# A change to a kernel

A Trainium2 kernel in Tile for eight cores. Each change is traced through the code before it is run; then its result is given, and at the end why.

## The inputs

From the reference program:

~~~python
D_MODEL = 1024
BATCH = 1
SEQ = 1024
DEPTH = 2
N_META = 16
D_MIX = 1024
FOURIER_HEADS = 4
FOURIER_HEAD_DIM = 64
D_FOURIER = FOURIER_HEADS * FOURIER_HEAD_DIM
POOL_WINDOWS = (2, 4, 8, 16)
N_POOL_GROUPS = 4
POOL_GROUP_DIM = 64
D_POOL = N_POOL_GROUPS * POOL_GROUP_DIM
MLA_HEADS = 4
QK_NOPE_DIM = 128
QK_ROPE_DIM = 64
V_HEAD_DIM = 128
D_ATTN = MLA_HEADS * V_HEAD_DIM
Q_LORA_RANK = 384
KV_LORA_RANK = 256
ROPE_THETA = 10000.0
QUERY_BLOCK = 128
NORM_EPS = 1e-6
IN_SIZES = (D_FOURIER, D_FOURIER, D_POOL, D_POOL, Q_LORA_RANK, KV_LORA_RANK, QK_ROPE_DIM, D_ATTN)
D_IN = 2 * D_FOURIER + 2 * D_POOL + Q_LORA_RANK + KV_LORA_RANK + QK_ROPE_DIM + D_ATTN
kernel_name = "hymba_fnet_pool_mla_encoder"
_drawn_inputs = setup_float32
def setup_float32(seed: int = 0) -> dict:
    key = jax.random.key(0)
    ks = jax.random.split(key, 13)
    f32 = jnp.float32
    nrm = lambda k, shape, fan: jax.random.normal(k, shape, f32) * (fan ** -0.5)
    return {
        "x": jax.random.normal(ks[0], (BATCH, SEQ, D_MODEL), f32),
        "meta_tokens": jax.random.normal(ks[1], (N_META, D_MODEL), f32),
        "norm_w": 1.0 + 0.02 * jax.random.normal(ks[2], (DEPTH, D_MODEL), f32),
        "w_in": nrm(ks[3], (DEPTH, D_MODEL, D_IN), D_MODEL),
        "fourier_w": nrm(ks[4], (DEPTH, FOURIER_HEADS, FOURIER_HEAD_DIM, FOURIER_HEAD_DIM), FOURIER_HEAD_DIM),
        "pool_w": nrm(ks[5], (DEPTH, N_POOL_GROUPS, POOL_GROUP_DIM, POOL_GROUP_DIM), POOL_GROUP_DIM),
        "pool_scale": 1.0 + 0.02 * jax.random.normal(ks[6], (DEPTH, D_POOL), f32),
        "q_norm_w": 1.0 + 0.02 * jax.random.normal(ks[7], (DEPTH, Q_LORA_RANK), f32),
        "w_uq": nrm(ks[8], (DEPTH, Q_LORA_RANK, MLA_HEADS * (QK_NOPE_DIM + QK_ROPE_DIM)), Q_LORA_RANK),
        "kv_norm_w": 1.0 + 0.02 * jax.random.normal(ks[9], (DEPTH, KV_LORA_RANK), f32),
        "w_ukv": nrm(ks[10], (DEPTH, KV_LORA_RANK, MLA_HEADS * (QK_NOPE_DIM + V_HEAD_DIM)), KV_LORA_RANK),
        "w_out": nrm(ks[11], (DEPTH, D_MIX, D_MODEL), D_MIX),
        "final_norm_w": 1.0 + 0.02 * jax.random.normal(ks[12], (D_MODEL,), f32),
    }
def setup_float32(seed=0):
    import zlib
    import numpy as np
    out = dict(_drawn_inputs(seed))
    spreads = {}
    factors = {'norm_w': 4.224,
     'pool_scale': 7.785,
     'q_norm_w': 8.0,
     'kv_norm_w': 8.0,
     'final_norm_w': 2.888}
    for name, (base, spread) in spreads.items():
        noise = np.random.default_rng([zlib.crc32(name.encode()), seed]).standard_normal(out[name].shape)
        drawn = base * np.exp(spread * noise) if base else spread * noise
        out[name] = __import__('jax').numpy.asarray(drawn.astype(out[name].dtype))
    for name, factor in factors.items():
        out[name] = (out[name] * factor).astype(out[name].dtype)
    return out
def setup_inputs():
    return {k: jnp.asarray(v).astype(jnp.bfloat16) for k, v in setup_float32(0).items()}
~~~

## The kernel

This version passes the check below.

~~~python
import numpy as np
import concourse.bass as bass
from concourse import mybir
F16 = mybir.dt.float16
F32 = mybir.dt.float32
BF = mybir.dt.bfloat16
AF = mybir.ActivationFunctionType
ALU = mybir.AluOpType
AX = mybir.AxisListType.X
G8 = [list(range(8))]
P = 128
NM = 16
N1 = 144
L = 1040
KD = 8
EPS = 1e-6
SCALE = 192.0 ** -0.5
OUT_S = 8.0
H_S = 1.0 / 16.0
MR = P - NM
GRP = [(0, 1, 2), (3, 4, 5), (6, 7)]
def input_shard_spec():
    return {"x": (None, ("core_a", "core_b", "hbm"), None)}
def _tables():
    pos = np.arange(L)
    tab = np.zeros((8, P, 9, 2, N1), np.float64)
    cs = np.zeros((8, P, N1), np.float64)
    band = np.zeros((8, P, 4, 3, N1), np.float64)
    inv = 1.0 / (10000.0 ** (np.arange(0, 64, 2) / 64.0))
    full = np.zeros((4, L, L))
    for g, w in enumerate((2, 4, 8, 16)):
        for t in range(L):
            lo, hi = max(0, t - w // 2), min(L, t + w // 2)
            full[g, lo:hi, t] += 1.0 / (hi - lo)
            full[g, t, t] -= 1.0
    for c in range(8):
        own = np.concatenate([NM + 128 * c + np.arange(128), np.arange(NM)])
        for r in range(9):
            rows = NM + 128 * r + np.arange(128) if r < 8 else np.arange(NM)
            ang = 2 * np.pi * ((rows[:, None] * own[None]) % L) / L
            lo = 0 if r < 8 else MR
            tab[c, lo:, r, 0] = np.cos(ang) / 32.0
            tab[c, lo:, r, 1] = np.sin(ang) / 32.0
        a = own[None].astype(np.float64) * inv[:, None]
        cs[c, 0:32] = np.cos(a)
        cs[c, 32:64] = np.cos(a)
        cs[c, 64:96] = -np.sin(a)
        cs[c, 96:128] = np.sin(a)
        edge = np.concatenate([NM + 128 * r + np.r_[0:8, 120:128] for r in range(8)])
        for g in range(4):
            sub = full[g][:, own]
            band[c, :, g, 0] = sub[NM + 128 * c: NM + 128 * c + 128]
            e = sub[edge].copy()
            e[16 * c: 16 * c + 16] = 0.0
            e[0:16, 128:] = sub[edge[0:16], 128:]
            band[c, :, g, 1] = e
            band[c, MR:, g, 2] = sub[:NM]
            if c == 0:
                band[c, :, g, 1][0:16, 128:] = 0.0
            else:
                band[c, :, g, 0][:, 128:] = 0.0
    c64 = 2 * np.pi * ((np.arange(64)[:, None] * np.arange(64)[None]) % 64) / 64
    misc = np.zeros((P, 5, P), np.float64)
    misc[:, 0] = np.eye(P)
    for b in range(2):
        misc[64 * b:64 * b + 64, 1, 64 * b:64 * b + 64] = np.cos(c64)
        misc[64 * b:64 * b + 64, 2, 64 * b:64 * b + 64] = np.sin(c64)
    ii = np.arange(P)
    misc[:, 3] = (ii[:, None] % 64) == (ii[None] % 64)
    misc[:, 4] = 1.0
    h = np.float16
    return (tab.reshape(8 * P, 9 * 2 * N1).astype(h), cs.reshape(8 * P, N1).astype(np.float32),
            band.reshape(8 * P, 4 * 3 * N1).astype(h), misc.reshape(P, 5 * P).astype(h))
def kernel(tc, ins, outs):
    nc = tc.nc
    tab_np, cs_np, band_np, misc_np = _tables()
    tab_d = nc.inline_tensor(tab_np, name="dft_tab")
    cs_d = nc.inline_tensor(cs_np, name="rope_tab")
    band_d = nc.inline_tensor(band_np, name="band_tab")
    misc_d = nc.inline_tensor(misc_np, name="misc_tab")
    from contextlib import ExitStack
    with ExitStack() as es:
        es.enter_context(tc.manual_schedule(engines={mybir.EngineType.PE, mybir.EngineType.SP}))
        Body(es, tc, ins, outs, tab_d, cs_d, band_d, misc_d).run()
class Body:
    def __init__(self, es, tc, ins, outs, tab_d, cs_d, band_d, misc_d):
        self.tc, self.nc, self.ins, self.outs = tc, tc.nc, ins, outs
        self.tab_d, self.cs_d, self.band_d, self.misc_d = tab_d, cs_d, band_d, misc_d
        self.cp = es.enter_context(tc.sbuf_pool(name="const", bufs=1))
        self.wp = es.enter_context(tc.sbuf_pool(name="work", bufs=1))
        self.ap = es.enter_context(tc.sbuf_pool(name="attn", bufs=2))
        self.pA = es.enter_context(tc.psum_pool(name="pA", bufs=2))
        self.pB = es.enter_context(tc.psum_pool(name="pB", bufs=4))
    def psA(self, shape, dt=F32, name="A"):
        return self.pA.tile(shape, dt, name=name, tag="A")
    def psB(self, shape, dt=F32, name="B"):
        return self.pB.tile(shape, dt, name=name, tag="B")
    def gated(self, gate, dma):
        if gate is not None:
            self.tc.add_manual_dep(
                dma.ins, gate.ins.name,
                mybir.DependencyInfo(mybir.DependencyClass.Sync, mybir.DependencyReason.DATA),
                reason="keep the gather ahead of this load on the DMA queues")
        return dma
    CH = [(1408, 1728), (1024, 1408), (0, 256), (512, 768), (1728, 2240), (256, 512), (768, 1024)]
    def load_chunk(self, l, i, gate=None):
        nc = self.nc
        a, b = self.CH[i]
        wi = self.ins["w_in"][l].rearrange("(k p) c -> p k c", p=P)
        t = self.cp.tile([P, KD, b - a], BF, name=f"w_in{l}_{a}", tag=f"w_in_{a}")
        self.w_in[l][(a, b)] = t
        self.gated(gate, nc.sync.dma_start(out=t[:], in_=wi[:, :, a:b]))
    def w(self, l, a, n=P):
        for (lo, hi), t in self.w_in[l].items():
            if lo <= a and a + n <= hi:
                return t[:, :, a - lo:a - lo + n]
    def load_early(self, l):
        nc, cp, ins = self.nc, self.cp, self.ins
        self.load_chunk(l, 0)
        t = cp.tile([P, 2, 4, 256], BF, name=f"w_ukv{l}")
        self.w_ukv.append(t)
        nc.sync.dma_start(out=t[:], in_=ins["w_ukv"][l].rearrange("(k p) (h c) -> p k h c", p=P, h=4))
        self.load_chunk(l, 1)
        t = cp.tile([P, 3, 4, 192], BF, name=f"w_uq{l}")
        self.w_uq.append(t)
        nc.sync.dma_start(out=t[:], in_=ins["w_uq"][l].rearrange("(k p) (h c) -> p k h c", p=P, h=4))
        self.load_chunk(l, 2)
        self.load_chunk(l, 3)
    def load_late(self, l, gate):
        nc, cp, ins = self.nc, self.cp, self.ins
        pid = self.pid
        if l == 0:
            self.gated(gate, nc.sync.dma_start(out=self.tab[:], in_=self.tab_d[bass.ds(pid * P, P), :].rearrange("p (r c) -> p r c", r=9)))
        for i in (4, 5, 6):
            self.load_chunk(l, i, gate)
        for b in range(2):
            for nm, t in (("fourier_w", self.fw_raw[l]), ("pool_w", self.pw_bd[l])):
                src = ins[nm][l].rearrange("(j b) c d -> b c j d", b=2)
                self.gated(gate, nc.sync.dma_start(out=t[64 * b:64 * b + 64, :, 64 * b:64 * b + 64], in_=src[b]))
        if l == 0:
            self.gated(gate, nc.sync.dma_start(out=self.band[:], in_=self.band_d[bass.ds(pid * P, P), :].rearrange("p (g r c) -> p g r c", g=4, r=3)))
        t = cp.tile([P, KD, 1024], BF, name=f"w_out{l}")
        self.w_out.append(t)
        wo = ins["w_out"][l].rearrange("(k p) c -> p k c", p=P)
        self.gated(gate, nc.sync.dma_start(out=t[:, 0:4], in_=wo[:, 0:4]))
        self.gated(gate, nc.sync.dma_start(out=t[:, 4:8], in_=wo[:, 4:8]))
    def run(self):
        tc, nc, cp, wp, ap, ins = self.tc, self.nc, self.cp, self.wp, self.ap, self.ins
        self.w_in = [{}, {}]
        self.w_ukv, self.w_uq, self.w_out = [], [], []
        self.fw_raw = [cp.tile([P, 2, P], BF, name=f"fw{l}") for l in range(2)]
        self.pw_bd = [cp.tile([P, 2, P], BF, name=f"pw{l}") for l in range(2)]
        x_sb = cp.tile([P, 1024], BF, name="x_sb")
        m_sb = cp.tile([P, 1024], BF, name="m_sb")
        vec = cp.tile([32, P], BF, name="vec")
        self.misc = misc = cp.tile([P, 5, P], F16, name="misc")
        self.cs = cs = cp.tile([P, N1], F32, name="cs")
        self.tab = cp.tile([P, 9, 2 * N1], F16, name="tab")
        self.band = cp.tile([P, 4, 3, N1], F16, name="band")
        ones_bf = self.ones_bf = cp.tile([P, P], BF, name="ones_bf")
        nc.vector.memset(ones_bf[:], 1.0)
        nc.vector.memset(m_sb[:], 0.0)
        eps1 = self.eps1 = cp.tile([P, 1], F32, name="eps1")
        nc.gpsimd.memset(eps1[:], EPS * H_S * H_S)
        eps2 = cp.tile([P, 1], F32, name="eps2")
        nc.gpsimd.memset(eps2[:], EPS / (OUT_S * OUT_S))
        pid0 = nc.scalar.partition_id()
        nc.sync.dma_start(out=x_sb[:], in_=ins["x"][0])
        nc.scalar.dma_start(out=misc[:], in_=self.misc_d[:, :].rearrange("p (a b) -> p a b", a=5))
        nc.scalar.dma_start(out=m_sb[MR:P], in_=ins["meta_tokens"][:, :])
        nc.scalar.dma_start(out=vec[0:16], in_=ins["norm_w"][:, :].rearrange("l (k p) -> (l k) p", p=P))
        nc.scalar.dma_start(out=vec[16:22], in_=ins["q_norm_w"][:, :].rearrange("l (k p) -> (l k) p", p=P))
        nc.scalar.dma_start(out=vec[22:26], in_=ins["kv_norm_w"][:, :].rearrange("l (k p) -> (l k) p", p=P))
        nc.scalar.dma_start(out=vec[26:30], in_=ins["pool_scale"][:, :].rearrange("l (k p) -> (l k) p", p=P))
        nc.scalar.preload_act_table_set("natural_log_exp_and_others")
        nc.scalar.dma_start(out=cs[:], in_=self.cs_d[bass.ds(pid0 * P, P), :])
        self.load_early(0)
        self.pid = nc.sync.partition_id()
        for l in range(2):
            nc.gpsimd.memset(self.fw_raw[l][:], 0.0)
            nc.gpsimd.memset(self.pw_bd[l][:], 0.0)
        def warm(n):
            wt = self.psA([P, P], name="warm")
            for i in range(n):
                nc.tensor.matmul(wt[:], ones_bf[:], ones_bf[:], start=True, stop=True)
        warm(24)
        ident = self.ident = misc[:, 0, :]
        self.dup64 = misc[:, 3, :]
        identb = self.identb = cp.tile([P, P], BF, name="identb")
        nc.vector.tensor_copy(identb[:], ident)
        self.ident_h = ident_h = cp.tile([P, P], F16, name="ident_h")
        nc.gpsimd.tensor_scalar(ident_h[:], ident, 1.0 / (H_S * OUT_S), None, op0=ALU.mult)
        self.zeros = cp.tile([P, P], F16, name="zeros")
        nc.gpsimd.memset(self.zeros[:], 0.0)
        self.Pr = [cp.tile([P, 9 * P], F16, name=f"Pr{i}") for i in range(3)]
        for t in self.Pr:
            nc.gpsimd.memset(t[:, 1024:1024 + MR], 0.0)
        self.qmz = cp.tile([P, 4, P], F16, name="qmz")
        nc.gpsimd.memset(self.qmz[:], 0.0)
        self.qrm = cp.tile([P, P], F16, name="qrm")
        nc.gpsimd.memset(self.qrm[:], 0.0)
        pxs = []
        for g, ds in enumerate(GRP):
            px = self.psB([P, len(ds), N1], name="px")
            for j, d in enumerate(ds):
                nc.tensor.matmul(px[:, j, 0:P], x_sb[:, d * P:(d + 1) * P], identb[:], start=True, stop=True)
                nc.tensor.matmul(px[:, j, P:N1], m_sb[:, d * P:(d + 1) * P], identb[:, MR:P], start=True, stop=True)
            pxs.append(px)
        pv = self.psB([P, 32], BF, name="pv")
        nc.tensor.transpose(pv[:, :30], vec[:30, :], identb[:30, :30])
        vcol = cp.tile([P, 32], F32, name="vcol")
        nc.vector.tensor_copy(vcol[:, :30], pv[:, :30])
        self.qnw = [vcol[:, 16:19], vcol[:, 19:22]]
        self.kvnw = [vcol[:, 22:24], vcol[:, 24:26]]
        self.psc = cp.tile([P, 4], F32, name="psc")
        nc.vector.tensor_scalar(self.psc[:], vcol[:, 26:30], 1.0 / OUT_S, None, op0=ALU.mult)
        self.nw = [vcol[:, 0:8], vcol[:, 8:16]]
        self.hT, self.xnT, self.sqx = [], [], []
        self.new_stream(0)
        for g, ds in enumerate(GRP):
            self.norm_group(0, pxs[g], ds)
        warm(24)
        self.mix = []
        self.layer(0)
        self.layer(1)
        pf = self.pf
        fs = cp.tile([P, 4], F32, name="fs")
        o_sb = cp.tile([P, 1024], BF, name="o_sb")
        nc.scalar.activation(o_sb[:], pf[:], AF.Square, scale=1.0 / 32.0, accum_out=fs[:, 0:1])
        nc.scalar.activation(fs[:, 1:2], fs[:, 0:1], AF.Ln, bias=eps2[:])
        nc.scalar.activation(fs[:, 2:3], fs[:, 1:2], AF.Exp, scale=-0.5)
        for half in range(2):
            sl = slice(half * 512, half * 512 + 512)
            nc.vector.scalar_tensor_tensor(o_sb[:, sl], pf[:, sl], fs[:, 2:3], self.fnw[:, sl], op0=ALU.mult, op1=ALU.mult)
        gO = self.w_out[0]
        with tc.collective(replica_groups=G8, shared_outs=[gO[:]], sems=1) as cc:
            inc = cc.remote_dma_broadcast_einops(gO[:], o_sb[:], remote_sem=cc.sems[0], repeat="R p f -> S p R f")
            cc.wait_inc(cc.sems[0], inc, acquire=[gO[:]])
        nc.sync.dma_start(out=self.outs[0][0].rearrange("(r p) c -> p r c", p=P), in_=gO[:])
    def new_stream(self, l):
        cp = self.cp
        self.hT.append(cp.tile([P, KD, N1], F16, name=f"hT{l}"))
        self.xnT.append(cp.tile([P, KD, N1], F16, name=f"xnT{l}", tag="xnT"))
        self.sqx.append(cp.tile([P, KD, N1], BF, name=f"sqx{l}", tag="sqx"))
    def norm_group(self, l, ps, ds):
        nc = self.nc
        h, x, sq = self.hT[l], self.xnT[l], self.sqx[l]
        sl = slice(ds[0], ds[-1] + 1)
        if l == 0:
            nc.vector.tensor_scalar(h[:, sl, :], ps, H_S, None, op0=ALU.mult)
        else:
            nc.vector.scalar_tensor_tensor(h[:, sl, :], ps, OUT_S * H_S, self.hT[0][:, sl, :], op0=ALU.mult, op1=ALU.add)
        for d in ds:
            if d % 3 == 2:
                nc.scalar.activation(x[:, d, :], h[:, d, :], AF.Copy, scale=self.nw[l][:, d:d + 1])
            else:
                nc.vector.tensor_scalar(x[:, d, :], h[:, d, :], self.nw[l][:, d:d + 1], None, op0=ALU.mult)
        nc.scalar.activation(sq[:, sl, :], h[:, sl, :], AF.Square)
    def layer(self, l):
        tc, nc, cp, wp, ap = self.tc, self.nc, self.cp, self.wp, self.ap
        NQ = N1 if l == 0 else P
        X = self.xnT[l]
        w_ukv, w_uq = self.w_ukv[l], self.w_uq[l]
        misc, cs, ident, ones_bf = self.misc, self.cs, self.ident, self.ones_bf
        psA, psB = self.psA, self.psB
        def proj(ps, lhs, n):
            for k in range(KD):
                nc.tensor.matmul(ps, lhs[:, k, :], X[:, k, :n], start=(k == 0), stop=(k == KD - 1))
        def rs(dst, src, tname):
            nc.scalar.activation(dst, src, AF.Ln)
            nc.scalar.activation(dst, dst, AF.Exp, scale=-0.5)
        sK = cp.tile([P, 5, P], F16, name=f"sK{l}")
        sV = cp.tile([P, 512], F16, name=f"sV{l}")
        sF = cp.tile([P, 288], F16, name=f"sF{l}")
        gK = cp.tile([P, 8, 640], F16, name=f"gK{l}", tag="gK")
        gV = cp.tile([P, 8, 512], F16, name=f"gV{l}", tag="gV")
        gF = cp.tile([P, 8, 288], F16, name=f"gF{l}", tag="gF")
        kM = wp.tile([P, 5, NM], F16, name="kM")
        mV = wp.tile([P, 512], F16, name="mV")
        wkr2 = wp.tile([P, KD, P], BF, name="wkr2")
        nc.vector.tensor_copy(wkr2[:, :, 0:64], self.w(l, 1664, 64))
        nc.vector.tensor_copy(wkr2[:, :, 64:96], self.w(l, 1696, 32))
        nc.vector.tensor_copy(wkr2[:, :, 96:128], self.w(l, 1664, 32))
        p0 = psB([P, 3, N1], name="p_kv")
        proj(p0[:, 0, :], self.w(l, 1408), N1)
        proj(p0[:, 1, :], self.w(l, 1536), N1)
        sq = wp.tile([P, 2, N1], BF, name="sq")
        nc.scalar.activation(sq[:], p0[:, 0:2, :], AF.Square)
        pms = psB([P, 2, N1], name="pms")
        for k in range(KD):
            nc.tensor.matmul(pms[:, 0, :], ones_bf[:], self.sqx[l][:, k, :], start=(k == 0), stop=(k == KD - 1))
        R1 = wp.tile([P, N1], F32, name="R1")
        we = wp.tile([P, N1], F32, name="we")
        nc.vector.tensor_scalar(we[:], pms[:, 0, :], EPS / 1024.0, EPS * EPS * H_S * H_S, op0=ALU.mult, op1=ALU.add)
        nc.scalar.activation(R1[:], pms[:, 0, :], AF.Ln, scale=1.0 / 1024.0, bias=self.eps1[:])
        nc.scalar.activation(R1[:], R1[:], AF.Exp, scale=-0.5)
        proj(p0[:, 2, :], wkr2[:], N1)
        for k in range(2):
            nc.tensor.matmul(pms[:, 1, :], ones_bf[:], sq[:, k, :], start=(k == 0), stop=(k == 1))
        Tk = wp.tile([P, N1], F32, name="Tk")
        nc.vector.scalar_tensor_tensor(Tk[:], pms[:, 1, :], 1.0 / 256.0, we[:], op0=ALU.mult, op1=ALU.add)
        rs(Tk[:], Tk[:], "tk")
        ckn = wp.tile([P, 2, N1], F16, name="ckn")
        for ct in range(2):
            nc.vector.scalar_tensor_tensor(ckn[:, ct, :], p0[:, ct, :], self.kvnw[l][:, ct:ct + 1], Tk[:], op0=ALU.mult, op1=ALU.mult)
        csR = wp.tile([P, N1], F32, name="csR")
        nc.vector.tensor_tensor(csR[:], cs[:], R1[:], op=ALU.mult)
        krp = wp.tile([P, N1], F16, name="krp")
        nc.vector.tensor_tensor(krp[:], p0[:, 2, :], csR[:], op=ALU.mult)
        pq3 = psB([P, 3, N1], name="p_q")
        for j in range(3):
            proj(pq3[:, j, :NQ], self.w(l, 1024 + j * P), NQ)
        sqq = wp.tile([P, 3, N1], BF, name="sqq")
        nc.scalar.activation(sqq[:, :, :NQ], pq3[:, :, :NQ], AF.Square)
        pk = [psB([P, 3, N1], name="pk0"), psB([P, 2, N1], name="pk1")]
        for h in range(4):
            o = pk[h // 3][:, h % 3, :]
            for ct in range(2):
                nc.tensor.matmul(o, w_ukv[:, ct, h, 0:128], ckn[:, ct, :], start=(ct == 0), stop=(ct == 1))
        nc.tensor.matmul(pk[1][:, 1, :], self.dup64, krp[:], start=True, stop=True)
        nc.vector.tensor_copy(sK[:, 0:3, :], pk[0][:, :, 0:P])
        nc.scalar.copy(sK[:, 3:5, :], pk[1][:, :, 0:P])
        nc.scalar.copy(kM[:, 0:3, :], pk[0][:, :, P:N1])
        nc.vector.tensor_copy(kM[:, 3:5, :], pk[1][:, :, P:N1])
        pvv = psA([P, 2, 512], name="pvv")
        for m in range(2):
            for ct in range(2):
                nc.tensor.matmul(pvv[:, m, :], ckn[:, ct, m * NM:m * NM + P], w_ukv[:, ct, :, 128:256], start=(ct == 0), stop=(ct == 1))
        nc.scalar.copy(sV[:], pvv[:, 0, :])
        nc.vector.tensor_copy(mV[:], pvv[:, 1, :])
        with tc.collective(replica_groups=G8, shared_outs=[gK[:], gV[:], gF[:]], sems=3) as cc:
            incs = [cc.remote_dma_broadcast_einops(gK[:], sK[:].rearrange("p a b -> p (a b)"), remote_sem=cc.sems[0], repeat="R p f -> S p R f")]
            incs.append(cc.remote_dma_broadcast_einops(gV[:], sV[:], remote_sem=cc.sems[1], repeat="R p f -> S p R f"))
            psq = psB([P, N1], name="psq")
            for k in range(3):
                nc.tensor.matmul(psq[:, :NQ], ones_bf[:], sqq[:, k, :NQ], start=(k == 0), stop=(k == 2))
            Tq = wp.tile([P, N1], F32, name="Tq")
            nc.vector.scalar_tensor_tensor(Tq[:, :NQ], psq[:, :NQ], 1.0 / 384.0, we[:, :NQ], op0=ALU.mult, op1=ALU.add)
            rs(Tq[:, :NQ], Tq[:, :NQ], "tq")
            cqn = wp.tile([P, 3, N1], F16, name="cqn")
            for k in range(3):
                nc.vector.scalar_tensor_tensor(cqn[:, k, :NQ], pq3[:, k, :NQ], self.qnw[l][:, k:k + 1], Tq[:, :NQ], op0=ALU.mult, op1=ALU.mult)
            wqr2 = wp.tile([P, 3, 4, P], BF, name="wqr2")
            nc.vector.tensor_copy(wqr2[:, :, :, 0:64], w_uq[:, :, :, 128:192])
            nc.vector.tensor_copy(wqr2[:, :, :, 64:96], w_uq[:, :, :, 160:192])
            nc.vector.tensor_copy(wqr2[:, :, :, 96:128], w_uq[:, :, :, 128:160])
            uT = wp.tile([P, 4, N1], F16, name="uT")
            pf_ = psB([P, 2, N1], name="p_f")
            proj(pf_[:, 0, :], self.w(l, 0), N1)
            proj(pf_[:, 1, :], self.w(l, 128), N1)
            R1b = R1[:, None, :].to_broadcast([P, 2, N1])
            nc.vector.tensor_tensor(uT[:, 0:2, :], pf_[:], R1b, op=ALU.mult)
            qn = wp.tile([P, 4, N1], F16, name="qn")
            qr = wp.tile([P, 4, N1], F16, name="qr")
            for hp in range(2):
                pq = psB([P, 2, N1], name="pq")
                pr = psB([P, 2, N1], name="pr")
                for hh in range(2):
                    h = hp * 2 + hh
                    for k in range(3):
                        nc.tensor.matmul(pq[:, hh, :NQ], w_uq[:, k, h, 0:128], cqn[:, k, :NQ], start=(k == 0), stop=(k == 2))
                for hh in range(2):
                    h = hp * 2 + hh
                    for k in range(3):
                        nc.tensor.matmul(pr[:, hh, :NQ], wqr2[:, k, h, :], cqn[:, k, :NQ], start=(k == 0), stop=(k == 2))
                nc.scalar.copy(qn[:, hp * 2:hp * 2 + 2, :NQ], pq[:, :, :NQ])
                nc.vector.tensor_tensor(qr[:, hp * 2:hp * 2 + 2, :NQ], pr[:, :, :NQ], cs[:, None, :NQ].to_broadcast([P, 2, NQ]), op=ALU.mult)
            if l == 0:
                qmz, qrm = self.qmz, self.qrm
                for h in range(4):
                    nc.gpsimd.tensor_copy(qmz[:, h, 32 * h:32 * h + NM], qn[:, h, P:N1])
                nc.gpsimd.tensor_copy(qrm[:].rearrange("p (h n) -> p h n", h=4)[:, :, 0:NM], qr[:, :, P:N1])
            pp_ = psB([P, 2, N1], name="p_p")
            proj(pp_[:, 0, :], self.w(l, 512), N1)
            proj(pp_[:, 1, :], self.w(l, 640), N1)
            nc.vector.tensor_tensor(uT[:, 2:4, :], pp_[:], R1b, op=ALU.mult)
            ptk = psB([P, 2, 2, P], F16, name="ptk")
            for m in range(2):
                for j in range(2):
                    nc.tensor.transpose(ptk[:, m, j, :], uT[:, j, m * NM:m * NM + P], ident)
            fM = wp.tile([P, 256], F16, name="fM")
            gate = nc.scalar.copy(sF[:, 0:256], ptk[:, 0].rearrange("p a b -> p (a b)"))
            nc.vector.tensor_copy(fM[:], ptk[:, 1].rearrange("p a b -> p (a b)"))
            ed = sF[:, 256:288].rearrange("p (a e) -> p a e", a=2)
            nc.gpsimd.tensor_copy(ed[:, :, 0:8], uT[:, 2:4, 0:8])
            nc.gpsimd.tensor_copy(ed[:, :, 8:16], uT[:, 2:4, 120:128])
            incs.append(cc.remote_dma_broadcast_einops(gF[:], sF[:], remote_sem=cc.sems[2], repeat="R p f -> S p R f"))
            cc.wait_inc(cc.sems[0], incs[0], acquire=[gK[:]])
            cc.wait_inc(cc.sems[1], incs[1], acquire=[gV[:]])
            cc.wait_inc(cc.sems[2], incs[2], acquire=[gF[:]])
        ptok = wp.tile([P, 3, 256], F16, name="ptok")
        pp2 = psB([P, 2, 2, P], F16, name="pp2")
        for m in range(2):
            for j in range(2):
                nc.tensor.transpose(pp2[:, m, j, :], uT[:, 2 + j, m * NM:m * NM + P], ident)
        nc.vector.tensor_copy(ptok[:, 0:2, :], pp2[:].rearrange("p m a b -> p m (a b)"))
        if l == 0:
            self.load_late(0, gate)
            self.load_early(1)
        w_out = self.w_out[l]
        gT = cp.tile([P, 8, N1], F16, name=f"gT{l}", tag="gT")
        mix = cp.tile([P, 8, N1], F16, name=f"mix{l}", tag="mix")
        gcols = [1728, 1856, 1984, 2112, 256, 384, 768, 896]
        def gates(grp):
            pg = psB([P, 3, N1], name="pg")
            n = len(grp)
            for j, gi in enumerate(grp):
                proj(pg[:, j, :NQ], self.w(l, gcols[gi]), NQ)
            sl = slice(grp[0], grp[-1] + 1)
            graw = ap.tile([P, 3, N1], F16, name="graw")
            gcl = ap.tile([P, 3, N1], F16, name="gcl")
            ge = ap.tile([P, 3, N1], F32, name="ge")
            nc.vector.tensor_tensor(graw[:, :n, :NQ], pg[:, :n, :NQ], R1[:, None, :NQ].to_broadcast([P, n, NQ]), op=ALU.mult)
            nc.vector.tensor_scalar(gcl[:, :n, :NQ], graw[:, :n, :NQ], -43.0, None, op0=ALU.max)
            nc.scalar.activation(ge[:, :n, :NQ], gcl[:, :n, :NQ], AF.Exp, scale=-1.0)
            nc.scalar.activation(ge[:, :n, :NQ], ge[:, :n, :NQ], AF.Ln, bias=1.0)
            nc.scalar.activation(gcl[:, :n, :NQ], ge[:, :n, :NQ], AF.Exp, scale=-1.0)
            nc.vector.tensor_tensor(gT[:, sl, :NQ], gcl[:, :n, :NQ], graw[:, :n, :NQ], op=ALU.mult)
        Zs = wp.tile([P, 2, 2, N1], F16, name="Zs")
        def fourier(ct):
            pz = psB([P, 2, N1], name="pz")
            for r in range(9):
                lhs = gF[:, r, ct * P:(ct + 1) * P] if r < 8 else fM[:, ct * P:(ct + 1) * P]
                rhs = self.tab[:, r, :].rearrange("p (a n) -> p a n", a=2)[:, :, :NQ]
                nc.tensor.matmul(pz[:, :, :NQ], lhs, rhs, start=(r == 0), stop=(r == 8))
            nc.vector.tensor_copy(Zs[:, ct, :, :NQ], pz[:, :, :NQ])
        def mixfp():
            nrm = 32.0 / np.sqrt(L * 64.0) / OUT_S
            fAB = wp.tile([P, 2, 2, P], F16, name="fAB")
            pab = psB([P, 2, 2, P], name="pab")
            for j in range(2):
                nc.tensor.matmul(pab[:, 0, j, :], misc[:, 1, :], self.fw_raw[l][:, j, :], start=True, stop=True)
                nc.tensor.matmul(pab[:, 1, j, :], misc[:, 2, :], self.fw_raw[l][:, j, :], start=True, stop=True)
            nc.scalar.activation(fAB[:, 0], pab[:, 0], AF.Copy, scale=float(nrm))
            nc.scalar.activation(fAB[:, 1], pab[:, 1], AF.Copy, scale=float(-nrm))
            edc = wp.tile([P, 2, 8, 16], F16, name="edc")
            nc.gpsimd.tensor_copy(edc[:], gF[:, :, 256:288].rearrange("p r (a e) -> p a r e", a=2))
            ped = psB([P, 256], F16, name="ped")
            for j in range(2):
                nc.tensor.transpose(ped[:, j * P:(j + 1) * P], edc[:, j].rearrange("p r e -> p (r e)"), ident)
            nc.vector.tensor_copy(ptok[:, 2, :], ped[:])
            py = psB([P, 2, N1], name="py")
            for ct in range(2):
                nc.tensor.matmul(py[:, ct, :NQ], fAB[:, 0, ct, :], Zs[:, ct, 0, :NQ], start=True, stop=False)
                nc.tensor.matmul(py[:, ct, :NQ], fAB[:, 1, ct, :], Zs[:, ct, 1, :NQ], start=False, stop=True)
            nc.vector.tensor_tensor(mix[:, 0:2, :NQ], py[:, :, :NQ], gT[:, 4:6, :NQ], op=ALU.mult)
            pls = wp.tile([P, 2, N1], F16, name="pls")
            for j in range(2):
                pp = psB([P, 2, N1], name="pp")
                for b in range(2):
                    g = 2 * j + b
                    for i, blk in enumerate((0, 2, 1)):
                        nc.tensor.matmul(pp[:, b, :NQ], ptok[:, i, j * P:(j + 1) * P], self.band[:, g, blk, :NQ], start=(i == 0), stop=(i == 2))
                for b in range(2):
                    sl = slice(64 * b, 64 * b + 64)
                    nc.scalar.copy(pls[sl, j, :NQ], pp[sl, b, :NQ])
            pyp = psB([P, 2, N1], name="pyp")
            for j in range(2):
                nc.tensor.matmul(pyp[:, j, :NQ], self.pw_bd[l][:, j, :], pls[:, j, :NQ], start=True, stop=True)
                nc.vector.scalar_tensor_tensor(mix[:, 2 + j, :NQ], pyp[:, j, :NQ], self.psc[:, 2 * l + j:2 * l + j + 1], gT[:, 6 + j, :NQ], op0=ALU.mult, op1=ALU.mult)
        tiles = [0, 1, 4, 2, 3] if l == 0 else [0, 1, 2, 3]
        nt = len(tiles)
        def qside(h):
            if h < 4:
                return [(qn[:, h, 0:P], h), (qr[:, h, 0:P], 4)]
            return [(self.qmz[:, hh, :], hh) for hh in range(4)] + [(self.qrm[:], 4)]
        psm = psB([P, 5, NM], name="psm")
        for h in tiles:
            q = qside(h)
            for c, (a, kk) in enumerate(q):
                nc.tensor.matmul(psm[:, h, :], a, kM[:, kk, :], start=(c == 0), stop=(c == len(q) - 1))
        Sm = wp.tile([P, 5, NM], F32, name="Sm")
        nc.vector.tensor_copy(Sm[:, 0:nt, :], psm[:, 0:nt, :])
        mM = wp.tile([P, 5], F32, name="mM")
        nc.vector.reduce_max(mM[:, 0:nt], Sm[:, 0:nt, :], axis=AX)
        PTs, Ss = {}, {}
        def score(i):
            h = tiles[i]
            q = qside(h)
            S = psA([P, 1024], name="S")
            for half in range(2):
                for c, (a, kk) in enumerate(q):
                    nc.tensor.matmul(S[:, half * 512:(half + 1) * 512], a, gK[:, half * 4:half * 4 + 4, kk * P:(kk + 1) * P], start=(c == 0), stop=(c == len(q) - 1))
            mx = ap.tile([P, 4], F32, name="mx")
            nc.vector.reduce_max(mx[:, 0:1], S[:, 0:512], axis=AX)
            nc.vector.tensor_scalar(mx[:, 1:2], mx[:, 0:1], mM[:, h:h + 1], None, op0=ALU.max)
            nc.vector.reduce_max(mx[:, 2:3], S[:, 512:1024], axis=AX)
            nc.vector.tensor_scalar(mx[:, 3:4], mx[:, 2:3], mx[:, 1:2], -SCALE, op0=ALU.max, op1=ALU.mult)
            Pr = self.Pr[i % 3]
            sm = ap.tile([P, 4], F32, name="sm")
            nc.scalar.activation(Pr[:, 0:1024], S[:], AF.Exp, bias=mx[:, 3:4], scale=SCALE, accum_out=sm[:, 1:2])
            nc.scalar.activation(Pr[:, 1024 + MR:], Sm[:, h, :], AF.Exp, bias=mx[:, 3:4], scale=SCALE, accum_out=sm[:, 0:1])
            nc.vector.tensor_tensor(sm[:, 2:3], sm[:, 0:1], sm[:, 1:2], op=ALU.add)
            nc.vector.reciprocal(sm[:, 3:4], sm[:, 2:3])
            nc.vector.tensor_scalar(Pr[:], Pr[:], sm[:, 3:4], None, op0=ALU.mult)
        def transp(i):
            Pr = self.Pr[i % 3]
            PT = PTs[i] = ap.tile([P, 9, P], F16, name="PT")
            pa = psB([P, 4, P], F16, name="pTa")
            pb = psB([P, 5, P], F16, name="pTb")
            for r in range(9):
                o = pa[:, r, :] if r < 4 else pb[:, r - 4, :]
                nc.tensor.transpose(o, Pr[:, r * P:(r + 1) * P], ident)
            nc.vector.tensor_copy(PT[:, 0:4, :], pa[:])
            nc.scalar.copy(PT[:, 4:9, :], pb[:])
        def pv_(i):
            h, PT = tiles[i], PTs[i]
            def vv(r, hh):
                return gV[:, r, hh * P:(hh + 1) * P] if r < 8 else mV[:, hh * P:(hh + 1) * P]
            if h < 4:
                po = psB([P, P], name="po")
                for r in range(9):
                    nc.tensor.matmul(po[:], vv(r, h), PT[:, r, :], start=(r == 0), stop=(r == 8))
                nc.vector.scalar_tensor_tensor(mix[:, 4 + h, 0:P], po[:], 1.0 / OUT_S, gT[:, h, 0:P], op0=ALU.mult, op1=ALU.mult)
            else:
                po = psB([P, 4, NM], name="pom")
                for hh in range(4):
                    for r in range(9):
                        nc.tensor.matmul(po[:, hh, :], vv(r, hh), PT[:, r, 32 * hh:32 * hh + NM], start=(r == 0), stop=(r == 8))
                nc.vector.scalar_tensor_tensor(mix[:, 4:8, P:N1], po[:], 1.0 / OUT_S, gT[:, 0:4, P:N1], op0=ALU.mult, op1=ALU.mult)
        if l == 0:
            def outproj(ks, last):
                if ks[0] == 0:
                    self.pho = psA([P, 2, 512], name="pho")
                    self.pho2 = psB([P, 2, N1], name="pho2")
                for g, ds in enumerate(GRP):
                    o = self.pho[:, g, 0:3 * N1].rearrange("p (a n) -> p a n", a=3) if g < 2 else self.pho2[:]
                    if ks[0] == 0:
                        nc.tensor.matmul(o, self.zeros[:], X[:, 0:len(ds), :], start=True, stop=False)
                    for j, d in enumerate(ds):
                        for k in ks:
                            nc.tensor.matmul(o[:, j, :], w_out[:, k, d * P:(d + 1) * P], mix[:, k, :], start=False, stop=(last and k == ks[-1] and j == len(ds) - 1))
                    if last:
                        self.norm_group(1, o, ds)
        else:
            def outproj(ks, last):
                if ks[0] == 0:
                    self.pf = psA([P, 1024], name="pfin")
                pf = self.pf
                for half in range(2):
                    sl = slice(half * 512, half * 512 + 512)
                    for k in ks:
                        nc.tensor.matmul(pf[:, sl], mix[:, k, 0:P], w_out[:, k, sl], start=(k == 0), stop=(last and k == ks[-1]))
                    if ks[0] == 0:
                        for dd in range(4):
                            d = half * 4 + dd
                            nc.tensor.matmul(pf[:, d * P:(d + 1) * P], self.hT[1][:, d, 0:P], self.ident_h[:], start=False, stop=False)
        F = [lambda: fourier(0), lambda: fourier(1), lambda: gates((0, 1, 2)), lambda: gates((3, 4, 5)), lambda: gates((6, 7)), mixfp]
        def fill(n=1):
            for _ in range(n):
                if F:
                    F.pop(0)()
        score(0)
        score(1)
        fill()
        transp(0)
        fill(2)
        pv_(0)
        for i in range(1, nt - 1):
            score(i + 1)
            transp(i)
            fill()
            pv_(i)
        fill(6)
        if l == 0:
            self.load_late(1, None)
            self.fnw = cp.tile([P, 1024], BF, name="fnw")
            nc.sync.dma_start(out=self.fnw[:], in_=self.ins["final_norm_w"][:].rearrange("(o d) -> o d", o=1).to_broadcast([P, 1024]))
            self.new_stream(1)
        outproj([0, 1, 2, 3] if l else [0, 1, 2, 3, 4, 5, 6], False)
        transp(nt - 1)
        if l:
            outproj([4, 5, 6], False)
        pv_(nt - 1)
        outproj([7], True)
~~~

## The check

Each version is built for the chip and then run in the instruction-level simulator with its race detector on. The run must end, and the outputs must be finite and agree with the reference within bounds. A version can fail by a data race, a semaphore race, a deadlock, NaN or inf, wrong values, a read of memory that it has not written, or a refusal by the build. The simulator fills memory that was never written with NaN and refuses most reads of bytes that still belong to an earlier tile. Tile gives a tile its slot at its first write; tiles of one tag take their slots in the order in which the code first writes them, while other ready work may be reordered; a deadlock over slots is found when the kernel is built.

## Change 1, to the kernel above

~~~diff
--- before.py
+++ after.py
@@ -80,7 +80,7 @@
     misc_d = nc.inline_tensor(misc_np, name="misc_tab")
     from contextlib import ExitStack
     with ExitStack() as es:
-        es.enter_context(tc.manual_schedule(engines={mybir.EngineType.PE, mybir.EngineType.SP}))
+        es.enter_context(tc.manual_schedule(engines={mybir.EngineType.PE, mybir.EngineType.SP, mybir.EngineType.DVE, mybir.EngineType.Activation}))
         Body(es, tc, ins, outs, tab_d, cs_d, band_d, misc_d).run()
 class Body:
     def __init__(self, es, tc, ins, outs, tab_d, cs_d, band_d, misc_d):
@@ -164,16 +164,16 @@
         nc.gpsimd.memset(eps1[:], EPS * H_S * H_S)
         eps2 = cp.tile([P, 1], F32, name="eps2")
         nc.gpsimd.memset(eps2[:], EPS / (OUT_S * OUT_S))
-        pid0 = nc.scalar.partition_id()
         nc.sync.dma_start(out=x_sb[:], in_=ins["x"][0])
-        nc.scalar.dma_start(out=misc[:], in_=self.misc_d[:, :].rearrange("p (a b) -> p a b", a=5))
-        nc.scalar.dma_start(out=m_sb[MR:P], in_=ins["meta_tokens"][:, :])
+        nc.sync.dma_start(out=misc[:], in_=self.misc_d[:, :].rearrange("p (a b) -> p a b", a=5))
+        nc.sync.dma_start(out=m_sb[MR:P], in_=ins["meta_tokens"][:, :])
         nc.scalar.dma_start(out=vec[0:16], in_=ins["norm_w"][:, :].rearrange("l (k p) -> (l k) p", p=P))
         nc.scalar.dma_start(out=vec[16:22], in_=ins["q_norm_w"][:, :].rearrange("l (k p) -> (l k) p", p=P))
         nc.scalar.dma_start(out=vec[22:26], in_=ins["kv_norm_w"][:, :].rearrange("l (k p) -> (l k) p", p=P))
         nc.scalar.dma_start(out=vec[26:30], in_=ins["pool_scale"][:, :].rearrange("l (k p) -> (l k) p", p=P))
+        pid0 = nc.scalar.partition_id()
+        nc.scalar.dma_start(out=cs[:], in_=self.cs_d[bass.ds(pid0 * P, P), :])
         nc.scalar.preload_act_table_set("natural_log_exp_and_others")
-        nc.scalar.dma_start(out=cs[:], in_=self.cs_d[bass.ds(pid0 * P, P), :])
         self.load_early(0)
         self.pid = nc.sync.partition_id()
         for l in range(2):
@@ -199,13 +199,6 @@
         nc.gpsimd.memset(self.qmz[:], 0.0)
         self.qrm = cp.tile([P, P], F16, name="qrm")
         nc.gpsimd.memset(self.qrm[:], 0.0)
-        pxs = []
-        for g, ds in enumerate(GRP):
-            px = self.psB([P, len(ds), N1], name="px")
-            for j, d in enumerate(ds):
-                nc.tensor.matmul(px[:, j, 0:P], x_sb[:, d * P:(d + 1) * P], identb[:], start=True, stop=True)
-                nc.tensor.matmul(px[:, j, P:N1], m_sb[:, d * P:(d + 1) * P], identb[:, MR:P], start=True, stop=True)
-            pxs.append(px)
         pv = self.psB([P, 32], BF, name="pv")
         nc.tensor.transpose(pv[:, :30], vec[:30, :], identb[:30, :30])
         vcol = cp.tile([P, 32], F32, name="vcol")
@@ -214,13 +207,30 @@
         self.kvnw = [vcol[:, 22:24], vcol[:, 24:26]]
         self.psc = cp.tile([P, 4], F32, name="psc")
         nc.vector.tensor_scalar(self.psc[:], vcol[:, 26:30], 1.0 / OUT_S, None, op0=ALU.mult)
-        self.nw = [vcol[:, 0:8], vcol[:, 8:16]]
+        nws = cp.tile([P, 8], F32, name="nws")
+        nc.vector.tensor_scalar(nws[:], vcol[:, 0:8], H_S, None, op0=ALU.mult)
+        self.nw = [nws, vcol[:, 8:16]]
+        pxs = []
+        for g, ds in enumerate(GRP):
+            px = self.psB([P, len(ds), N1], name="px")
+            for j, d in enumerate(ds):
+                nc.tensor.matmul(px[:, j, 0:P], x_sb[:, d * P:(d + 1) * P], identb[:], start=True, stop=True)
+                nc.tensor.matmul(px[:, j, P:N1], m_sb[:, d * P:(d + 1) * P], identb[:, MR:P], start=True, stop=True)
+            pxs.append(px)
         self.hT, self.xnT, self.sqx = [], [], []
         self.new_stream(0)
         for g, ds in enumerate(GRP):
-            self.norm_group(0, pxs[g], ds)
+            for j, d in enumerate(ds):
+                if d % 2:
+                    nc.scalar.activation(self.xnT[0][:, d, :], pxs[g][:, j, :], AF.Copy, scale=nws[:, d:d + 1])
+                else:
+                    nc.vector.tensor_scalar(self.xnT[0][:, d, :], pxs[g][:, j, :], nws[:, d:d + 1], None, op0=ALU.mult)
+        for g, ds in enumerate(GRP):
+            sl = slice(ds[0], ds[-1] + 1)
+            nc.scalar.activation(self.sqx[0][:, sl, :], pxs[g][:], AF.Square, scale=H_S)
+            nc.vector.tensor_scalar(self.hT[0][:, sl, :], pxs[g][:], H_S, None, op0=ALU.mult)
         warm(24)
-        self.mix = []
+        self.pxs = pxs
         self.layer(0)
         self.layer(1)
         pf = self.pf
@@ -246,16 +256,26 @@
         nc = self.nc
         h, x, sq = self.hT[l], self.xnT[l], self.sqx[l]
         sl = slice(ds[0], ds[-1] + 1)
-        if l == 0:
-            nc.vector.tensor_scalar(h[:, sl, :], ps, H_S, None, op0=ALU.mult)
-        else:
-            nc.vector.scalar_tensor_tensor(h[:, sl, :], ps, OUT_S * H_S, self.hT[0][:, sl, :], op0=ALU.mult, op1=ALU.add)
+        nc.vector.scalar_tensor_tensor(h[:, sl, :], ps, OUT_S * H_S, self.hT[0][:, sl, :], op0=ALU.mult, op1=ALU.add)
         for d in ds:
             if d % 3 == 2:
                 nc.scalar.activation(x[:, d, :], h[:, d, :], AF.Copy, scale=self.nw[l][:, d:d + 1])
             else:
                 nc.vector.tensor_scalar(x[:, d, :], h[:, d, :], self.nw[l][:, d:d + 1], None, op0=ALU.mult)
         nc.scalar.activation(sq[:, sl, :], h[:, sl, :], AF.Square)
+    def prep_kr(self, l, eng):
+        t = self.wp.tile([P, KD, P], BF, name=f"wkr2{l}")
+        eng.tensor_copy(t[:, :, 0:64], self.w(l, 1664, 64))
+        eng.tensor_copy(t[:, :, 64:96], self.w(l, 1696, 32))
+        eng.tensor_copy(t[:, :, 96:128], self.w(l, 1664, 32))
+        return t
+    def prep_qr(self, l, eng):
+        t = self.wp.tile([P, 3, 4, P], BF, name=f"wqr2{l}")
+        w = self.w_uq[l]
+        eng.tensor_copy(t[:, :, :, 0:64], w[:, :, :, 128:192])
+        eng.tensor_copy(t[:, :, :, 64:96], w[:, :, :, 160:192])
+        eng.tensor_copy(t[:, :, :, 96:128], w[:, :, :, 128:160])
+        return t
     def layer(self, l):
         tc, nc, cp, wp, ap = self.tc, self.nc, self.cp, self.wp, self.ap
         NQ = N1 if l == 0 else P
@@ -277,41 +297,58 @@
         gF = cp.tile([P, 8, 288], F16, name=f"gF{l}", tag="gF")
         kM = wp.tile([P, 5, NM], F16, name="kM")
         mV = wp.tile([P, 512], F16, name="mV")
-        wkr2 = wp.tile([P, KD, P], BF, name="wkr2")
-        nc.vector.tensor_copy(wkr2[:, :, 0:64], self.w(l, 1664, 64))
-        nc.vector.tensor_copy(wkr2[:, :, 64:96], self.w(l, 1696, 32))
-        nc.vector.tensor_copy(wkr2[:, :, 96:128], self.w(l, 1664, 32))
+        wkr2 = self.prep_kr(l, nc.vector) if l == 0 else self.wkr2
         p0 = psB([P, 3, N1], name="p_kv")
-        proj(p0[:, 0, :], self.w(l, 1408), N1)
-        proj(p0[:, 1, :], self.w(l, 1536), N1)
+        pq3 = psB([P, 3, N1], name="p_q")
+        lk = [self.w(l, 1408), self.w(l, 1536), wkr2]
+        lq = [self.w(l, 1024 + j * P) for j in range(3)]
+        if l == 0:
+            for j in range(2):
+                proj(p0[:, j, :], lk[j], N1)
+        else:
+            for t in (p0, pq3):
+                nc.tensor.matmul(t[:], self.zeros[:], self.hT[0][:, 0:3, :], start=True, stop=False)
+            for k in range(KD):
+                for j in range(3):
+                    nc.tensor.matmul(p0[:, j, :], lk[j][:, k, :], X[:, k, :], start=False, stop=(k == KD - 1 and j == 2))
+                for j in range(3):
+                    nc.tensor.matmul(pq3[:, j, :NQ], lq[j][:, k, :], X[:, k, :NQ], start=False, stop=(k == KD - 1 and j == 2))
         sq = wp.tile([P, 2, N1], BF, name="sq")
         nc.scalar.activation(sq[:], p0[:, 0:2, :], AF.Square)
         pms = psB([P, 2, N1], name="pms")
+        if l:
+            for k in range(2):
+                nc.tensor.matmul(pms[:, 1, :], ones_bf[:], sq[:, k, :], start=(k == 0), stop=(k == 1))
         for k in range(KD):
             nc.tensor.matmul(pms[:, 0, :], ones_bf[:], self.sqx[l][:, k, :], start=(k == 0), stop=(k == KD - 1))
+        if l == 0:
+            proj(p0[:, 2, :], wkr2[:], N1)
+            for k in range(2):
+                nc.tensor.matmul(pms[:, 1, :], ones_bf[:], sq[:, k, :], start=(k == 0), stop=(k == 1))
         R1 = wp.tile([P, N1], F32, name="R1")
         we = wp.tile([P, N1], F32, name="we")
+        Tk = wp.tile([P, N1], F32, name="Tk")
         nc.vector.tensor_scalar(we[:], pms[:, 0, :], EPS / 1024.0, EPS * EPS * H_S * H_S, op0=ALU.mult, op1=ALU.add)
+        nc.vector.scalar_tensor_tensor(Tk[:], pms[:, 1, :], 1.0 / 256.0, we[:], op0=ALU.mult, op1=ALU.add)
         nc.scalar.activation(R1[:], pms[:, 0, :], AF.Ln, scale=1.0 / 1024.0, bias=self.eps1[:])
+        nc.scalar.activation(Tk[:], Tk[:], AF.Ln)
         nc.scalar.activation(R1[:], R1[:], AF.Exp, scale=-0.5)
-        proj(p0[:, 2, :], wkr2[:], N1)
-        for k in range(2):
-            nc.tensor.matmul(pms[:, 1, :], ones_bf[:], sq[:, k, :], start=(k == 0), stop=(k == 1))
-        Tk = wp.tile([P, N1], F32, name="Tk")
-        nc.vector.scalar_tensor_tensor(Tk[:], pms[:, 1, :], 1.0 / 256.0, we[:], op0=ALU.mult, op1=ALU.add)
-        rs(Tk[:], Tk[:], "tk")
+        nc.scalar.activation(Tk[:], Tk[:], AF.Exp, scale=-0.5)
+        csR = wp.tile([P, N1], F32, name="csR")
+        nc.vector.tensor_tensor(csR[:], cs[:], R1[:], op=ALU.mult)
         ckn = wp.tile([P, 2, N1], F16, name="ckn")
         for ct in range(2):
             nc.vector.scalar_tensor_tensor(ckn[:, ct, :], p0[:, ct, :], self.kvnw[l][:, ct:ct + 1], Tk[:], op0=ALU.mult, op1=ALU.mult)
-        csR = wp.tile([P, N1], F32, name="csR")
-        nc.vector.tensor_tensor(csR[:], cs[:], R1[:], op=ALU.mult)
         krp = wp.tile([P, N1], F16, name="krp")
         nc.vector.tensor_tensor(krp[:], p0[:, 2, :], csR[:], op=ALU.mult)
-        pq3 = psB([P, 3, N1], name="p_q")
-        for j in range(3):
-            proj(pq3[:, j, :NQ], self.w(l, 1024 + j * P), NQ)
+        if l == 0:
+            for j in range(3):
+                proj(pq3[:, j, :NQ], lq[j], NQ)
         sqq = wp.tile([P, 3, N1], BF, name="sqq")
         nc.scalar.activation(sqq[:, :, :NQ], pq3[:, :, :NQ], AF.Square)
+        psq = psB([P, N1], name="psq")
+        for k in range(3):
+            nc.tensor.matmul(psq[:, :NQ], ones_bf[:], sqq[:, k, :NQ], start=(k == 0), stop=(k == 2))
         pk = [psB([P, 3, N1], name="pk0"), psB([P, 2, N1], name="pk1")]
         for h in range(4):
             o = pk[h // 3][:, h % 3, :]
@@ -331,19 +368,13 @@
         with tc.collective(replica_groups=G8, shared_outs=[gK[:], gV[:], gF[:]], sems=3) as cc:
             incs = [cc.remote_dma_broadcast_einops(gK[:], sK[:].rearrange("p a b -> p (a b)"), remote_sem=cc.sems[0], repeat="R p f -> S p R f")]
             incs.append(cc.remote_dma_broadcast_einops(gV[:], sV[:], remote_sem=cc.sems[1], repeat="R p f -> S p R f"))
-            psq = psB([P, N1], name="psq")
-            for k in range(3):
-                nc.tensor.matmul(psq[:, :NQ], ones_bf[:], sqq[:, k, :NQ], start=(k == 0), stop=(k == 2))
             Tq = wp.tile([P, N1], F32, name="Tq")
             nc.vector.scalar_tensor_tensor(Tq[:, :NQ], psq[:, :NQ], 1.0 / 384.0, we[:, :NQ], op0=ALU.mult, op1=ALU.add)
             rs(Tq[:, :NQ], Tq[:, :NQ], "tq")
             cqn = wp.tile([P, 3, N1], F16, name="cqn")
             for k in range(3):
                 nc.vector.scalar_tensor_tensor(cqn[:, k, :NQ], pq3[:, k, :NQ], self.qnw[l][:, k:k + 1], Tq[:, :NQ], op0=ALU.mult, op1=ALU.mult)
-            wqr2 = wp.tile([P, 3, 4, P], BF, name="wqr2")
-            nc.vector.tensor_copy(wqr2[:, :, :, 0:64], w_uq[:, :, :, 128:192])
-            nc.vector.tensor_copy(wqr2[:, :, :, 64:96], w_uq[:, :, :, 160:192])
-            nc.vector.tensor_copy(wqr2[:, :, :, 96:128], w_uq[:, :, :, 128:160])
+            wqr2 = self.prep_qr(l, nc.vector) if l == 0 else self.wqr2
             uT = wp.tile([P, 4, N1], F16, name="uT")
             pf_ = psB([P, 2, N1], name="p_f")
             proj(pf_[:, 0, :], self.w(l, 0), N1)
@@ -401,6 +432,10 @@
         gT = cp.tile([P, 8, N1], F16, name=f"gT{l}", tag="gT")
         mix = cp.tile([P, 8, N1], F16, name=f"mix{l}", tag="mix")
         gcols = [1728, 1856, 1984, 2112, 256, 384, 768, 896]
+        late = []
+        def flush():
+            while late:
+                late.pop(0)()
         def gates(grp):
             pg = psB([P, 3, N1], name="pg")
             n = len(grp)
@@ -415,7 +450,7 @@
             nc.scalar.activation(ge[:, :n, :NQ], gcl[:, :n, :NQ], AF.Exp, scale=-1.0)
             nc.scalar.activation(ge[:, :n, :NQ], ge[:, :n, :NQ], AF.Ln, bias=1.0)
             nc.scalar.activation(gcl[:, :n, :NQ], ge[:, :n, :NQ], AF.Exp, scale=-1.0)
-            nc.vector.tensor_tensor(gT[:, sl, :NQ], gcl[:, :n, :NQ], graw[:, :n, :NQ], op=ALU.mult)
+            late.append(lambda: nc.vector.tensor_tensor(gT[:, sl, :NQ], gcl[:, :n, :NQ], graw[:, :n, :NQ], op=ALU.mult))
         Zs = wp.tile([P, 2, 2, N1], F16, name="Zs")
         def fourier(ct):
             pz = psB([P, 2, N1], name="pz")
@@ -473,7 +508,7 @@
         nc.vector.tensor_copy(Sm[:, 0:nt, :], psm[:, 0:nt, :])
         mM = wp.tile([P, 5], F32, name="mM")
         nc.vector.reduce_max(mM[:, 0:nt], Sm[:, 0:nt, :], axis=AX)
-        PTs, Ss = {}, {}
+        PTs, sms = {}, {}
         def score(i):
             h = tiles[i]
             q = qside(h)
@@ -490,6 +525,9 @@
             sm = ap.tile([P, 4], F32, name="sm")
             nc.scalar.activation(Pr[:, 0:1024], S[:], AF.Exp, bias=mx[:, 3:4], scale=SCALE, accum_out=sm[:, 1:2])
             nc.scalar.activation(Pr[:, 1024 + MR:], Sm[:, h, :], AF.Exp, bias=mx[:, 3:4], scale=SCALE, accum_out=sm[:, 0:1])
+            sms[i] = sm
+        def norm(i):
+            sm, Pr = sms[i], self.Pr[i % 3]
             nc.vector.tensor_tensor(sm[:, 2:3], sm[:, 0:1], sm[:, 1:2], op=ALU.add)
             nc.vector.reciprocal(sm[:, 3:4], sm[:, 2:3])
             nc.vector.tensor_scalar(Pr[:], Pr[:], sm[:, 3:4], None, op0=ALU.mult)
@@ -502,7 +540,7 @@
                 o = pa[:, r, :] if r < 4 else pb[:, r - 4, :]
                 nc.tensor.transpose(o, Pr[:, r * P:(r + 1) * P], ident)
             nc.vector.tensor_copy(PT[:, 0:4, :], pa[:])
-            nc.scalar.copy(PT[:, 4:9, :], pb[:])
+            nc.vector.tensor_copy(PT[:, 4:9, :], pb[:])
         def pv_(i):
             h, PT = tiles[i], PTs[i]
             def vv(r, hh):
@@ -546,6 +584,8 @@
                             d = half * 4 + dd
                             nc.tensor.matmul(pf[:, d * P:(d + 1) * P], self.hT[1][:, d, 0:P], self.ident_h[:], start=False, stop=False)
         F = [lambda: fourier(0), lambda: fourier(1), lambda: gates((0, 1, 2)), lambda: gates((3, 4, 5)), lambda: gates((6, 7)), mixfp]
+        if l:
+            F = F[2:5] + F[0:2] + F[5:]
         def fill(n=1):
             for _ in range(n):
                 if F:
@@ -553,16 +593,25 @@
         score(0)
         score(1)
         fill()
+        norm(0)
         transp(0)
-        fill(2)
+        fill()
+        norm(1)
+        fill()
+        flush()
         pv_(0)
         for i in range(1, nt - 1):
             score(i + 1)
             transp(i)
             fill()
+            norm(i + 1)
+            flush()
             pv_(i)
         fill(6)
-        if l == 0:
+        flush()
+        if l == 0:
+            self.wkr2 = self.prep_kr(1, nc.gpsimd)
+            self.wqr2 = self.prep_qr(1, nc.gpsimd)
             self.load_late(1, None)
             self.fnw = cp.tile([P, 1024], BF, name="fnw")
             nc.sync.dma_start(out=self.fnw[:], in_=self.ins["final_norm_w"][:].rearrange("(o d) -> o d", o=1).to_broadcast([P, 1024]))
~~~

### Trace

1. The hunks in the diff's order.
 - `manual_schedule` also takes DVE and Activation.
 - Start-up loads: `misc` and `m_sb` move to the sync queue; `pid0` and the `cs` load move.
 - The `px` tiles (tag B) come after `pv`; a new `nws` [P,8] F32; the layer 0 norm is written inline from PSUM; `norm_group` loses its l == 0 arm.
 - `prep_kr` and `prep_qr` make `wkr2{l}` and `wqr2{l}` per layer.
 - Layer 1 interleaves `p0` and `pq3` behind a zero matmul; the `pms`, `Tk`, `R1` order changes; `psq` moves ahead of the collective.
 - `gates` defers its last multiply into `late`, and `flush` emits it.
 - `score` loses its normalisation to `norm(i)`; the second `PT` copy goes to VectorE.
 - F is reordered for layer 1; the fill sequence changes; layer 1's weight preparation goes to GpSimd.

2. Start-up. Does `cs` use `pid0` before it exists? `pid0 = nc.scalar.partition_id()` stands one line above the load. `m_sb` is memset on VectorE and then partly loaded by sync; this is a tracked write after write on one tile. `nws` is written from `vcol` before the `xnT[0]` writes, and `new_stream(0)` precedes those. The scale is px·nw·H_S, equal to h·nw in the old form. `Square` with scale H_S equals the square of h. The values agree.

3. Tag B slots (4) over start-up and layer 0. First writes run `pv`, `px0`, `px1`, `px2`, `p0`, `pms`, `pq3`, `psq`, `pk0`, `pk1`, `pf_`. `pq3` is created early, but in layer 0 its first write is the `proj` after `krp`. Fifth is `p0`, which needs `pv`, read by the `vcol` copy earlier. `pms`, `pq3` and `psq` need the three `px`, whose last reads are the `Square` and `hT` lines ahead of `layer(0)`. `pk0` and `pk1` need `p0` and `pms`; `p0` is last read by `krp`, ahead on VectorE. `pms` is last read by the `we`, `Tk` and `R1` lines. `pf_` needs one of the slots of `pq3`, `psq`, `pk0` and `pk1`, all last read by lines ahead of `uT`. No reader sits behind the writer that waits for it.

4. Layer 1 opening. `nc.tensor.matmul(t[:], self.zeros[:], self.hT[0][:, 0:3, :], start=True, stop=False)` covers 3·144 = 432 columns, within one bank of 512. The Trainium skill's PSUM page states that a starting matmul clears the bank's written bits and sets those of its output columns, so the later `start=False` products add to zero. All operands are finite. `pq3` takes columns :128 of each third only, and those are covered. Sums are sound.

5. Prepared weights. `prep_kr(1, nc.gpsimd)` reads `self.w(1, 1664, 64)`, from chunk (1408, 1728) of layer 1, issued by `load_early(1)` earlier in layer 0. `wqr2` reads `w_uq[1]`, loaded in the same call. Both are SBUF tensors, so GpSimd may touch them. The names differ per layer, so the growth is 2048 + 3072 bytes per partition. A rough sum of the const, work and attn pools is 159008 + 26580 + 11584 = 197172 bytes against about 212992, so there is room.

6. `norm` split. `sm` has two slots under `ap`. `score(0)` and `score(1)` write sm0 and sm1. `score(2)` writes the third after `norm(0)` and `norm(1)`, which are the readers of the first two. `Pr[i % 3]` is normalised before `transp(i)`: norm(0) before transp(0), norm(1) before the loop's transp(1), and norm(i+1) in each trip before transp(i+1). For the final tile, norm(nt-1) occurs in trip i = nt-2. This closes.

7. Deferred gates, layer 0. `graw`, `gcl` and `ge` come from `self.ap`, `bufs=2`. The deferred multiply `nc.vector.tensor_tensor(gT[:, sl, :NQ], gcl..., graw...)` is the last reader of `graw` and `gcl`. F is f0, f1, g012, g345, g67, mixfp. First fill f0, second f1, third g012, then `flush()`. Trip i=1 runs g345 and flushes; trip i=2 runs g67 and flushes; trip i=3 runs mixfp. At most one multiply is pending. The gT rows are also ready: pv_(0) and pv_(1) use rows 0 and 1, the meta tile at i=2 needs rows 0 to 3 (flushed at i=1), and mixfp needs 4 to 7 (flushed at i=2). The lambda's names belong to one call of `gates`, so no late binding goes astray.

8. Deferred gates, layer 1. `F = F[2:5] + F[0:2] + F[5:]` gives g012, g345, g67, f0, f1, mixfp. The opening is `fill()`, `norm(0)`, `transp(0)`, `fill()`, `norm(1)`, `fill()`, `flush()`. Are three gates calls issued before any flush? Yes.
 - Fill 1, g012: `graw` #1 and `gcl` #1 take slots; multiply 1 goes into `late`.
 - Fill 2, g345: `graw` #2 and `gcl` #2 take the other slots; multiply 2 goes into `late`.
 - Fill 3, g67: `nc.vector.tensor_tensor(graw[:, :n, :NQ], pg...)` is the first write of `graw` #3 and needs a slot of two.
 Layer 0's last flush left its own multiplies emitted, so those slots were free for #1 and #2, but nothing frees one for #3.

9. Can a slot come free before that write? `graw` #1 is released after its last accessor, multiply 1, which only `late.pop(0)()` emits in the `flush()` after fill 3. Both are `nc.vector` instructions. If VectorE could be reordered, multiply 1 could go first, since its inputs are ready. The first hunk puts `mybir.EngineType.DVE` into `manual_schedule`, so VectorE keeps code order: the `graw` #3 write stands ahead of multiply 1 and waits for it. The cycle is write #3 → slot of `graw` #1 → multiply 1 → behind write #3 on the same engine. `gcl` has the same cycle behind it. `fill` and `norm` contain no flush. No timing changes this.

10. Remaining places. `outproj` and the final stage have unchanged bodies. The `PT` copies on VectorE read `pa` and `pb` from PSUM into SBUF, with one PSUM input each, which is legal. `late` is drained before `mixfp` in layer 1 as well, had the code got that far. The internals of the collective and of `manual_schedule` are not printed; the forecast needs only code order on VectorE.

11. Weighing. Steps 2 to 7 leave no fault. Steps 8 and 9 give a cycle over the two `graw` slots in layer 1 on every schedule, and a slot deadlock is found when the kernel is built, before any value is computed. The forecast is a deadlock at build, at the third `gates` call of layer 1.

Verdict before the run: it deadlocks (chance of passing: 4 in 100).

### Result

The version deadlocked.

~~~text
concourse.bass_interp.DeadlockException: Deadlock detected!
Tile graw_1422 (needed by I-1425, InstTensorTensor from kernel.py::448) is waiting for a slot of tag 'graw' (without tag= or offset=, a tile's tag is its name) of pool 'attn' (bufs=2); all of that tag's slots are held by graw_1344, graw_1394.
Tile pz_1471 (needed by I-1472, InstMatmult from kernel.py::460) is waiting for a slot of tag 'B' of pool 'pB' (bufs=4); all of that tag's slots are held by pTa_1458, pTb_1459, pg_1405, po_1433.
If the tiles on a line above must be live at the same time, raise bufs= for their tag or give some of them another tag.
Core 0, ins I-1426, InstTensorScalarPtr from kernel.py::449 deadlocked waiting for instruction I-1425, InstTensorTensor from kernel.py::448 to complete in instruction I-1426
Core 0, ins I-1427, InstActivation from kernel.py::450 deadlocked waiting for instruction I-1426, InstTensorScalarPtr from kernel.py::449 to complete in instruction I-1427
Core 0, ins I-1428, InstActivation from kernel.py::451 deadlocked waiting for instruction I-1427, InstActivation from kernel.py::450 to complete in instruction I-1428
Core 0, ins I-1429, InstActivation from kernel.py::452 deadlocked waiting for instruction I-1426, InstTensorScalarPtr from kernel.py::449 to complete in instruction I-1429
Core 0, ins I-1429, InstActivation from kernel.py::452 deadlocked waiting for instruction I-1428, InstActivation from kernel.py::451 to complete in instruction I-1429
Core 0, ins I-1429, InstActivation from kernel.py::452 deadlocked waiting for instruction I-1427, InstActivation from kernel.py::450 to complete in instruction I-1429
Core 0, ins I-1430, InstTensorTensor from kernel.py::453 deadlocked waiting for instruction I-1426, InstTensorScalarPtr from kernel.py::449 to start in instruction I-1430
Core 0, ins I-1431, InstTensorTensor from kernel.py::453 deadlocked waiting for instruction I-1430, InstTensorTensor from kernel.py::453 to start in instruction I-1431
[cut]
~~~

## Trying a fix

Steps 8 and 9 found this fault: graw_1422 is the third layer 1 tile, while graw_1344 and graw_1394 await their multiplies in `late`. The wait of pz_1471 follows from it. The repair must flush before the third gates call; one line supplies that without a third buffer.

~~~diff
--- before.py
+++ after.py
@@ -598,4 +598,5 @@
         fill()
         norm(1)
+        flush()
         fill()
         flush()
~~~

Both pending multiplies now stand before the third `graw` write on VectorE, so two slots suffice. In layer 0 the added flush finds `late` empty. Afterwards `pz` waits for `pg`, read ahead of it, and `sm`, `PT`, `S` and `mix` also have their readers in earlier code. No space is added. The remaining risk is a value or race fault in layer 1 that the deadlock hid, such as in the zero-seeded sums. Chance of passing: 86 in 100.

The patched version passed the check.

The run confirms that one `flush()` ahead of the third opening fill breaks the cycle; the patched version was not run on a chip. The patch cures the fault and gives up a little deferral: two multiplies now precede that fill's VectorE work. "must flush before the third gates call" is too strong: `bufs=3` for the pool `attn` would also supply a slot, for 5792 more bytes per partition before padding, untried.

## Why change 1 failed

The check's own rule decides the case: a tile takes its slot at its first write. On an engine kept in code order, a last read there of the tile that frees the slot has to stand ahead of that write. The starting kernel met this because each `gates` call emitted its own last multiply; in layer 0 a `flush()` falls between successive `gates` calls.

On a chip. The build stops while the instructions are being ordered, so no program exists and nothing reaches a chip.

The trace in hindsight. The forecast was right, by the true cause; steps 8 and 9 decided it.

Step 5 is false in one number: "159008" for the const pool recounts, without padding, to 159048, which is 40 bytes more, as much as `nws` (32) and `eps1` and `eps2` (8) take together. The sum is then 197212, not "197172"; there is still room.

Step 10 says that the internals of `manual_schedule` are not printed. Step 9 rests on its keeping code order on VectorE, and the message's "to start" waits on I-1426 and I-1430 bear that out.

The patched version passed, so the check found no second fault behind the deadlock.

To carry over. When a change defers the last reader of a rotating tile or reorders the calls that write it, follow each layer's order and count at each first write the tiles, that one included, whose last read is not yet emitted. Where those writes and reads are kept in code order on one engine, the count must never pass `bufs`.
